# A change to a kernel

A Trainium2 kernel in raw Bass. Each change is traced through the code before it is run; then its result is given, and at the end why.

## The inputs

From the reference program:

~~~python
D_MODEL = 1024
BATCH = 1
SEQ = 256
DEPTH = 2
QBLK = 128
NORM_EPS = 1e-6
ROPE_BASE = 10000.0
MAX_POS_OFFSET = 4096
A_HEADS = 8
A_HEAD_DIM = 64
IDX_HEADS = 4
IDX_DIM = 64
DSA_TOPK = 256
A_WIDTH = A_HEADS * A_HEAD_DIM
B_HEADS = 4
B_QK_DIM = 64
B_V_DIM = 128
RET_CHUNK = 128
B_WIDTH = B_HEADS * B_V_DIM
C_HEADS = 4
C_QK_DIM = 64
C_V_DIM = 128
C_WIDTH = C_HEADS * C_V_DIM
D_HEADS = 8
D_NOPE_DIM = 64
D_ROPE_DIM = 32
D_V_DIM = 64
D_Q_LORA = 256
D_KV_LORA = 128
D_WIDTH = D_HEADS * D_V_DIM
EVEN_MIX_WIDTH = A_WIDTH + B_WIDTH
ODD_MIX_WIDTH = C_WIDTH + D_WIDTH
EVEN_WIDTHS = (A_WIDTH, A_WIDTH, A_WIDTH, A_WIDTH,
               IDX_HEADS * IDX_DIM, IDX_DIM, IDX_HEADS,
               B_HEADS * B_QK_DIM, B_HEADS * B_QK_DIM,
               B_WIDTH, B_WIDTH)
ODD_WIDTHS = (C_HEADS * 2 * C_QK_DIM, C_HEADS * 2 * C_QK_DIM,
              C_WIDTH, C_WIDTH,
              D_Q_LORA, D_KV_LORA, D_ROPE_DIM, D_WIDTH)
EVEN_IN = sum(EVEN_WIDTHS)
N_MEM = 256
def setup_inputs(seed=0):
    out = dict(first_inputs(seed))
    for name, value in second_inputs(seed + 1).items():
        if name != "x":
            out[name + "_2"] = value
    return out
def setup_inputs(seed=0):
    import zlib
    import numpy as np
    out = dict(_drawn_inputs(seed))
    spreads = {}
    factors = {'diff_subln': 4.51,
     'mla_q_norm': 8.0,
     'mla_kv_norm': 8.0,
     'a_cmp_pe_k_2': 8.0,
     'a_cmp_pe_v_2': 8.0,
     'b_w_mem_kv_2': 2.913,
     'ffn_conv_b_2': 8.0}
    for name, (base, spread) in spreads.items():
        noise = np.random.default_rng([zlib.crc32(name.encode()), seed]).standard_normal(out[name].shape)
        drawn = base * np.exp(spread * noise) if base else spread * noise
        out[name] = jnp.asarray(drawn.astype(out[name].dtype))
    for name, factor in factors.items():
        out[name] = (out[name] * factor).astype(out[name].dtype)
    return out
~~~

## The kernel

This version passes the check below. Parts that the changes do not touch are left out, as marked.

~~~python
import math
from contextlib import ExitStack
import numpy as np
import concourse.bass as bass
from concourse import mybir
F = mybir.dt.float32
R = mybir.dt.float32r
I32 = mybir.dt.int32
ALU = mybir.AluOpType
ACT = mybir.ActivationFunctionType
AX = mybir.AxisListType.X
P = 128
T = 256
# ... lines 14 to 25 left out
def span(start, n):
    return list(range(start, start + n))
def stream_plan():
# ... lines 29 to 31 left out
        plan.append(dict(name=name, key=key, layer=layer, cols=np.array(cols), kts=kts, split=split))
    def tiles(name, key, cols, layer=0, only=None):
        for t, c in enumerate(range(0, len(cols), P)):
            if only is None or t in only:
                unit(name, key, cols[c:c + P], K8, layer)
    def chunk(name, key, cols, kts=K8, layer=0, split=True):
        per = max(1, UNIT // len(cols))
        for a in range(0, len(kts), per):
            unit(name, key, cols, kts[a:a + per], layer, split)
    for z, nm in enumerate(("a", "b")):
        tiles(f"mk{z}", f"{nm}_w_mem_kv_2", span(0, 256))
    for z, nm in enumerate(("a", "b")):
        chunk(f"mv{z}", f"{nm}_w_mem_kv_2", span(256, 256))
    e = "w_in_even"
    chunk("e_av", e, span(1024, 512))
    tiles("e_idx", e, span(2048, 256) + span(2304, 64) + span(2368, 4))
    turned = []
    for base in (2372, 2628):
        for s in (0, 32):
            for h in range(4):
                turned += span(base + 64 * h + s, 32)
    tiles("e_rot", e, turned)
    chunk("e_bv", e, span(2884, 512))
    tiles("e_q", e, span(0, 512))
    tiles("e_k", e, span(512, 512))
    tiles("e_ag", e, span(1536, 512))
# ... lines 58 to 67 stand in the diff
    for c in (0, 512):
        unit("o_uq", "mla_w_uq", qcols[c:c + 512], [0, 1])
    kn, kv = [], []
    for h in range(8):
        kn += span(128 * h, 64)
        kv += span(128 * h + 64, 64)
    unit("o_ukv", "mla_w_ukv", kn + kv, [0])
    tiles("o_dg", o, span(2464, 512))
    tiles("o_k", o, span(512, 512))
    chunk("o_cg", o, span(1536, 512))
    chunk("o_out", "w_out_odd", span(0, DM), list(MIX_ORDER["o"]))
    a = "a_w_in_2"
    chunk("a_v", a, span(960, 64) + span(1088, 64) + span(1152, 36))
    tiles("a_c", a, span(768, 128) + span(896, 64) + span(1024, 64))
    tiles("a_qm", a, span(1188, 256))
    tiles("a_q", a, span(0, 768))
# ... lines 84 to 98 left out
    tiles("b_qm", "b_w_in_2", span(768, 256))
# ... lines 100 to 102 left out
        tiles("b_k", "shared_w_kv_2", span(0, 768), only=(t,))
        tiles("b_q", "b_w_in_2", span(0, 768), only=(t,))
# ... lines 105 to 142 left out
    ps = np.arange(P)
# ... lines 144 to 169 left out
class Engine:
# ... lines 171 to 176 left out
    def wait_ge(self, topic, *key):
        t = self.tally
        if t.sems is None:
            return
        v = t.at[topic, key] if key else t.count.get(topic, 0)
        if v > self.seen.get(topic, 0):
            self.i.wait_ge(t.sems[topic], v)
            self.seen[topic] = v
    def sig(self, topic, *key, by=1):
        self.tally.mark(topic, key, by)
        return (self.tally.sems[topic] if self.tally.sems else None), by
    def fill(self, bank, *emptied_by):
        for step in self.emptied.get(bank, ()):
            self.wait_ge(*step)
        self.emptied[bank] = emptied_by
def listed(text):
    return [tuple(int(w) if w.isdigit() else w for w in step.split()) for step in text.split(",")]
ORDER = dict(
# ... lines 195 to 209 left out
    even=dict(
# ... lines 211 to 235 left out
        T 1 1 0, T 1 1 1, lo 3, rt 0 1, lo 2, rt 0 2, lo 1, rt 1 0, lo 4, rt 1 1, lo 1, rt 1 2, lo 1, iw, sum e_rot 0, score 0, rt 2 0,
        sum e_rot 1, lo 3, sum e_rot 2, sum e_rot 3, score 1, top 0, top 1, lo 3, top 2, top 3, top 4, lo 1, sum e_q 0, top 5, lo 1,
        sum e_q 1, sum e_q 2, dec 0, top 6, dec 1, lo 2, sum e_k 0, top 7, dec 2, sum e_q 3, dec 3, topmask, lo 1, sum e_k 1, lo 2,
        rstat 0, sum e_k 2, sum e_k 3, rstat 1, rout 0, mask d0 0, brow, mask d0 1, sum e_ag 0, sum e_ag 1, lo 3, mask d1 0, mul d0,
        mask d1 1, rout 1, sum e_ag 2, sum e_ag 3, mask d2 0, mask d2 1, pt d0, mul d1, lo 1, mul d2, pt d1, gated d0, lo 1, outlo d0,
# ... lines 241 to 244 left out
        rope 0, rope 1, rope 2, rope 3, rroot 0, rroot 1, rms post0 0, rms pre1 0, rms post0 1, rms pre1 1""")),
    odd=dict(
        pe=listed("""
        chunk o_lora 0 0, clow o_lora 0 0, chunk o_lora 1 0, chunk o_v 0 0, clow o_lora 1 0, chunk o_lora 2 0, clow o_lora 2 0,
        chunk o_lora 3 0, clow o_lora 3 0, T 3 1 0, chunk o_v 1 0, T 3 1 1, chunk o_lora 0 1, clow o_lora 0 1, chunk o_lora 1 1,
# ... lines 250 to 256 stand in the diff
        clow o_cg 0 1, chunk o_cg 1 1, chunk o_cg 2 0, log x2, chunk o_cg 2 1, clow o_cg 1 1, clow o_cg 2 0, clow o_cg 2 1,
        chunk o_cg 3 0, clow o_cg 3 0, chunk o_cg 3 1, clow o_cg 3 1, turn x0 0, turn x1 0, proj o 0 0, plow o 0 0, proj o 1 0,
        turn x2 0, val x0, val x1, val x2, proj o 0 1, proj o 1 1, plow o 1 0, proj o 2 0, plow o 2 0, plow o 0 1, plow o 1 1,
        proj o 2 1, proj o 3 1, mix o 2, proj o 3 0, plow o 3 0, plow o 2 1, proj o 4 0, mix o 3, plow o 4 0, plow o 3 1, proj o 5 0,
# ... lines 261 to 267 stand in the diff
        exp x0 0, exp x0 1, exp x1 0, exp x1 1, hi 1, tbl 4, out l2, exp x2 0, exp x2 1, chunk o_cg 0, pt x0, hi 2, chunk o_cg 1, pt x1,
# ... lines 269 to 275 stand in the diff
        mask x1 0, mask x1 1, mul x0, mask x2 0, mask x2 1, mul x1, mul x2, lo 1, outlo l1, outlo l2, lo 3, fin x0, fin x1, fin x2,
        gate o 0, gate o 1, mix o 2, lo 2, mix o 3, lo 2, gain post1 0 0, gain post1 0 1, xw o 0 0, xw o 0 1, lo 2, T 5 0 0, T 5 0 1,
        gain post1 1 0, gain post1 1 1, xw o 1 0, xw o 1 1"""),
        pool=listed("""
        lora 0, lora 1, diff x0, diff x1, diff x2, rms post1 0, rms post1 1""")),
    nsa=dict(
        pe=listed("""
        chunk a_v 0 0, clow a_v 0 0, chunk a_v 1 0, clow a_v 1 0, T 5 1 0, T 5 1 1, chunk a_v 0 1, chunk a_v 1 1, clow a_v 0 1,
        clow a_v 1 1, tile a_c 0, tlow a_c 0, tile a_c 1, tlow a_c 1, tile a_qm 0, tlow a_qm 0, tile a_qm 1, tlow a_qm 1, w1 k 0, w1 k 1,
        w1 k 2, log m0, tile a_q 0, tile a_q 1, log m1, tlow a_q 0, tlow a_q 1, turn m0 0, turn m0 1, w1 k 3, w1 v 0, w1 v 1, w1 v 2,
        w1 v 3, log n0, tile a_q 2, tlow a_q 2, log n1, comp1, tile a_q 3, tlow a_q 3, turn m1 0, turn m1 1, log n2, val m0, comp3,
        tile a_q 4, tlow a_q 4, val m1, turn n0 0, turn n0 1, tile a_q 5, tlow a_q 5, turn n1 0, log n3, cmp, proj a 0 0, turn n1 1,
        turn n2 0, log n4, proj a 1 0, proj a 0 1, plow a 0 0, proj a 1 1, cmpt 0, turn n2 1, plow a 0 1, val n0, plow a 1 0, turn n3 0,
# ... lines 289 to 425 left out
def _build(nc, ctx, inp, out_dram, plan):
# ... lines 427 to 442 left out
    ident = sb("ident", [P, P])
# ... lines 444 to 457 left out
    ps = ctx.enter_context(nc.psum_tensor("ps", [P, 8, 512], F))
    brow = nc.dram_tensor("brow", [12, 16 * 392], F, kind="Internal").ap()
    decay = tb[:, 0:1536].rearrange("p (h n) -> p h n", h=4)
    rot = tb[:, 1536:2560].rearrange("p (k n) -> p k n", k=4)
# ... lines 462 to 468 left out
    half = [slice(0, 512), slice(512, 1024)]
# ... lines 470 to 473 left out
    l2lo = r2[:, 768:1536].rearrange("p (k n) -> p k n", k=3)
# ... lines 475 to 490 left out
    def st(key, n):
        if key not in stats:
            at = sum(m for _, m in stats.values())
# ... lines 494 to 497 left out
    A = Area()
    E = dict(qT=A.get(4, T), kT=A.get(4, T), iqT=A.get(2, T), ikT=A.get(T), iw=A.get(2, 4), av=A.get(2, 512),
             bv=A.get(2, 512), ag=A.get(4, T), pre=A.get(4, T), post=A.get(4, T), sc=A.get(384),
             dmask=A.get(384), rtmp=A.get(2, T), mx8=A.get(2, 8))
    E["bg"] = E["pre"].rearrange("p k n -> p (k n)").rearrange("p (q n) -> p q n", q=2)
    A = Area()
    O = dict(qT=A.get(4, T), kT=A.get(4, T), vv=A.get(2, 512), dg=A.get(4, T), qf=A.get(8, T),
# ... lines 505 to 510 stand in the diff
             vbd=A.get(4, 64), kcmp=A.get(32), pc=A.get(2, 384), pcT=A.get(2, 384), more=A.get(6, 512))
    N["hrow"] = N["pcT"].rearrange("p q n -> p (q n)")[:, 0:512]
    A = Area()
    M = dict(qT=A.get(6, T), kT=A.get(6, T), vv=A.get(2, 768), qmT=A.get(2, T), more=A.get(6, 512))
    A = Area()
    FFN = dict(apad=A.get(2, 2 * 258), cvt=A.get(2, 512), gf=A.get(2, 512), up0=A.get(2, 512), up=A.get(2, T))
    U, unit_name = {}, []
    for u, p in enumerate(plan):
        U.setdefault(p["name"], []).append(u)
        unit_name.append(p["name"])
    split_units = [u for u, p in enumerate(plan) if p["split"]]
    split_no = {u: j for j, u in enumerate(split_units)}
# ... lines 523 to 530 stand in the diff
        if name in TILED or (name[0:4] == "f_in" and name not in CHUNKED):
            return "lin", name, U[name].index(u)
        if name in ("o_uq", "o_ukv"):
            return "lin", name, (3 if name == "o_ukv" else 2 * U[name].index(u) + 1)
        if u == U[name][-1]:
            if name in CHUNKED:
                return "lin", name, 1
# ... lines 538 to 547 left out
    BANK = {}
    def in_turn(*what, n=3):
        for k, w in enumerate(what):
            BANK[w] = k % n
    def both(name):
        return [(name, 0), (name, 1)]
    def each(name):
# ... lines 555 to 561 stand in the diff
            *[(f"b_{z}", t) for t in (4, 5) for z in "kq"])
    groups = []
    def group(kind, q, sides, h0, n, at, W=None, z=0):
        g = Group(len(groups), kind, q, sides, P * (q + 1) if W is None else W, h0, n, at, z)
        g.m, g.l = st(f"m{g.g}", 2 * len(sides[0])), st(f"l{g.g}", 2 * len(sides[0]))
        groups.append(g)
# ... lines 568 to 632 left out
    def act_split(a, n):
        for u in split_units[a.split:a.split + n]:
# ... lines 635 to 638 left out
            a.i.activation(whi[:, j % NSPLIT, 0:n], raw[:, j % NRAW, 0:n], ACT.Copy).then_inc(*a.sig("hi", u))
# ... lines 640 to 644 left out
            d.i.tensor_tensor(wlo[:, j % NSPLIT, 0:n], raw[:, j % NRAW, 0:n], whi[:, j % NSPLIT, 0:n].bitcast(F), ALU.subtract).then_inc(*d.sig("lo", u))
            d.split += 1
    SOURCE = dict(m=0, e=1, o=3, a=5, f_in0=7, b=8, f_in1=10)
    MERGED = ("mk0", "mk1", "e_rot", "e_q", "e_k", "e_ag", "o_q", "o_dg", "o_k", "a_qm", "a_q", "b_qm", "b_k", "b_q")
    def ready(name, t):
        return "sum" if name in MERGED else "ev", name, t
# ... lines 651 to 660 stand in the diff
        b, m = BANK[name, t], len(plan[u]["cols"])
        p.fill(b, emptied_by(name, t))
        pe_keep(p, b, "tile", name, t)
        p.wait_ge("tlo", SOURCE[name[0]], 3)
        p.wait_ge("hi", u)
# ... lines 666 to 673 left out
    def pe_tile_low(p, name, t):
# ... lines 675 to 680 left out
        mm.then_inc(*p.sig("lin", name, t))
# ... lines 682 to 688 left out
    def act_half(a, name, t):
        dst, scale = home(name, t)
        a.wait_ge("lin", name, t)
        a.i.activation(dst, ps[:, BANK[name, t], T:2 * T], ACT.Copy, scale=scale).then_inc(*a.sig("half", name, t))
    def dve_sum(d, name, t):
        dst, scale = home(name, t)
        d.wait_ge("half", name, t)
        if scale == 1.0:
            d.i.tensor_tensor(dst, ps[:, BANK[name, t], 0:T], dst, ALU.add).then_inc(*d.sig("sum", name, t))
        else:
            d.i.scalar_tensor_tensor(dst, ps[:, BANK[name, t], 0:T], scale, dst, ALU.mult, ALU.add).then_inc(*d.sig("sum", name, t))
    def chunk_of(name, k, q):
        first = name[0:4] == "f_in"
        src = SOURCE[name[0:5] if first else name[0]]
        u, n = U[name][k], CHUNKED[name]
        return u, n, 4 + q if first else BANK[name, q], src, k * (UNIT // n), len(plan[u]["kts"])
# ... lines 705 to 711 stand in the diff
        for kl in range(nk):
            p.wait_ge("thi", src, 2 * q + (k0 + kl) // 4)
            p.i.matmul(ps[:, b, 0:n], thi[:, k0 + kl, q * P:q * P + P], wh[:, kl, :], start=k == 0 and kl == 0, stop=False)
        for kl in range(nk):
            p.wait_ge("tlo", src, 2 * q + (k0 + kl) // 4)
            p.i.matmul(ps[:, b, 0:n], tlo[:, k0 + kl, q * P:q * P + P], wh[:, kl, :], start=False, stop=False)
    def pe_chunk_low(p, name, k, q):
# ... lines 719 to 724 left out
        if final:
            mm.then_inc(*p.sig("lin", name, q))
# ... lines 727 to 772 left out
    def act_mix(a, s, i):
        hi, _, n = mixed(2 * i)
        a.wait_ge("mix_t", s, i)
        a.i.activation(hi[:, n:n + 2, :], ps[:, 6, :].rearrange("p (k n) -> p k n", k=2), ACT.Copy).then_inc(*a.sig("mix_hi", s, i))
    def dve_mix(d, s, i):
        hi, lo, n = mixed(2 * i)
# ... lines 779 to 787 left out
        hi, lo, k = mixed(n)
# ... lines 789 to 821 left out
    def act_seed_x(a, l, q, z):
        a.wait_ge("xw", "ab"[l], q, z)
        a.i.activation(ps[:, 2 * q + z, :], x[:, q, half[z]], ACT.Copy, scale=ALPHA).then_inc(*a.sig("seeded", l, q, z))
# ... lines 825 to 859 left out
    def pe_log(p, g):
# ... lines 861 to 864 left out
        if g.kind == "dsa":
            p.wait_ge(*ready("e_q", h1 // 2))
            p.wait_ge(*ready("e_k", h1 // 2))
        elif g.kind == "mla":
            p.wait_ge("evd", "o_uq", h1 // 2)
            p.wait_ge("ev", "o_ukv", 1)
            p.wait_ge("ev", "krep")
        elif g.kind == "diff":
            p.wait_ge(*ready("o_q", h1))
            p.wait_ge(*ready("o_k", h1))
        elif g.kind == "mem":
            p.wait_ge(*ready(("a_qm", "b_qm")[g.z], 1))
            p.wait_ge(*ready(f"mk{g.z}", 1))
        elif g.kind == "nsa":
            p.wait_ge(*ready("a_q", h1 // 2))
            p.wait_ge("ev", "a_c", 1)
        else:
            p.wait_ge(*ready("b_q", h1 // 2))
            p.wait_ge(*ready("b_k", h1 // 2))
# ... lines 884 to 887 left out
        mm.then_inc(*p.sig("log", g.g))
    def pe_turn(p, g, side):
        bank = g.turn_banks[(g.g + side) % len(g.turn_banks)]
# ... lines 891 to 896 left out
    def pe_val(p, g):
# ... lines 898 to 906 left out
        if g.kind == "dsa":
            p.wait_ge("ev", "e_av", 1)
        elif g.kind == "mla":
            p.wait_ge("evd", "o_ukv", 3)
        elif g.kind == "diff":
            p.wait_ge("ev", "o_v", 1)
# ... lines 913 to 961 left out
        for src, (hi, _) in out_tiles(s, g):
# ... lines 963 to 966 left out
        for src, (hi, lo) in out_tiles(s, g):
            last = d.i.tensor_tensor(lo, src, hi.bitcast(F), ALU.subtract)
        last.then_inc(*d.sig("out_lo", g.g))
    def dve_mask(d, g, s):
# ... lines 971 to 973 left out
        elif g.kind in ("nsa", "moba"):
# ... lines 975 to 983 left out
        d.wait_ge("log", g.g)
# ... lines 985 to 1004 left out
    def dve_scale(d, g):
# ... lines 1006 to 1010 left out
        if g.kind == "nsa":
# ... lines 1012 to 1014 left out
            d.i.tensor_tensor(l, l, gates, ALU.mult).then_inc(*d.sig("dve"))
            d.wait_ge("dve")
        for s in range(2):
            v = g.slots[s][:, 0:n * W].rearrange("p (c w) -> p c w", c=n)
            d.i.tensor_tensor(v, v, g.l[:, s * n:s * n + n].unsqueeze(2).to_broadcast([P, n, W]), ALU.mult).then_inc(*d.sig("mul", g.g, s))
    def dve_mul(d, g):
# ... lines 1021 to 1028 left out
        d.i.tensor_scalar(g.l[:, n:2 * n], g.l[:, n:2 * n], st("lam", 4)[:, 3:4], None, ALU.mult).then_inc(*d.sig("dve"))
# ... lines 1030 to 1038 left out
    def act_pt(a, g):
        n, bank = len(g.turned[0]) * g.W, g.turn_banks[g.g % len(g.turn_banks)]
# ... lines 1041 to 1045 left out
        a.i.activation(g.pts[0][:, 0:n], ps[:, bank, 0:n], ACT.Copy).then_inc(*a.sig("pt_act", g.g))
    def dve_pt(d, g):
        n, bank = len(g.turned[1]) * g.W, g.turn_banks[(g.g + 1) % len(g.turn_banks)]
# ... lines 1049 to 1069 left out
    def dve_gate(d, s, q):
        at, gate = (512, E["bg"]) if s == "e" else (0, O["cg"])
        if s == "e":
            d.wait_ge("ret_out", q)
            d.wait_ge("ev", "e_bg", q)
        else:
            d.wait_ge("ev", "o_cg", q)
            d.wait_ge("fin", diff[-1].g)
        v = rows[:, q, at:at + 512]
        d.i.tensor_tensor(v, v, gate[:, q, :], ALU.mult).then_inc(*d.sig("gated", s, q))
# ... lines 1080 to 1121 left out
    def dve_gained(d, key, q, n):
# ... lines 1123 to 1133 left out
        d.i.tensor_tensor(rows[:, q, half[n]], source, gain[:, half[n]], ALU.mult).then_inc(*d.sig("gained", key, q, n))
# ... lines 1135 to 1158 left out
    def dve_centre(d, s, q, n):
        gain = dve_vec(d, NORMS[s][0])
        d.wait_ge("var", s, q)
        d.i.scalar_tensor_tensor(rows[:, q, half[n]], ps[:, 2 * q + n, :], moments(s, q)[1][:, 0:1], gain[:, half[n]],
                                 ALU.subtract, ALU.mult).then_inc(*d.sig("normed", s, q, n))
    def dve_write(d, s, q, n):
# ... lines 1165 to 1167 left out
        d.i.scalar_tensor_tensor(x[:, q, half[n]], rows[:, q, half[n]], moments(s, q)[1][:, 1:2], shift[:, half[n]],
                                 ALU.mult, ALU.add).then_inc(*d.sig("xw", s, q, n))
    def pool_layer_norm(g, s, q):
        pool_root(g, moments(s, q)[1][:, 1:2], LN_EPS, (s, q), "var", s, q)
    def sp_start(s):
        s.i.dma_start(ident[:, :], inp["ident"]).then_inc(*s.sig("c_ident", "all", by=16))
# ... lines 1174 to 1191 left out
    def act_rotation(a, z):
# ... lines 1193 to 1195 left out
        a.i.activation(rot[:, 2 * z + 1, :], rr, ACT.Sin).then_inc(*a.sig("sin", z))
        a.wait_ge("cos_angle", z)
        a.i.activation(rot[:, 2 * z, :], ang, ACT.Sin).then_inc(*a.sig("cos", z))
# ... lines 1199 to 1206 left out
    def dve_rotation(d, z, k):
# ... lines 1208 to 1211 left out
        if k == 0 and z < 2:
# ... lines 1213 to 1215 left out
            d.i.tensor_scalar(ang, fpos, cols[:, z:z + 1], None, ALU.mult).then_inc(*d.sig("angle"))
            d.wait_ge("angle")
            d.i.tensor_scalar(kk, ang, 1.0 / (2 * math.pi), MAGIC, ALU.mult, ALU.add).then_inc(*d.sig("angle"))
            d.wait_ge("angle")
            d.i.tensor_scalar(kk, kk, MAGIC, None, ALU.subtract).then_inc(*d.sig("angle"))
        elif k == 1:
            for n, c in enumerate((C1, C2, C3)):
                d.wait_ge("angle")
                d.i.scalar_tensor_tensor(rr, kk, -c, rr if n else ang, ALU.mult, ALU.add).then_inc(*d.sig("angle"))
            d.wait_ge("angle")
            d.i.tensor_scalar(rr, rr, 3.1415925, -3.1415925, ALU.min, ALU.max).then_inc(*d.sig("turned_angle", z))
        elif k == 2:
            d.wait_ge("abs", z)
            d.i.tensor_scalar(ang, ang, -1.0, math.pi / 2, ALU.mult, ALU.add).then_inc(*d.sig("cos_angle", z))
        else:
            d.wait_ge("cos", 1)
            d.i.tensor_scalar(rot[:, 3, :], rot[:, 3, :], cols[:, 2:3], None, ALU.mult).then_inc(*d.sig("rot", 0))
            d.wait_ge("rot", 0)
            for o, y in ((64, 2), (96, 3)):
                d.i.tensor_copy(csr[o:o + 32, :], rot[o:o + 32, y, :]).then_inc(*d.sig("rot", o))
# ... lines 1236 to 1254 left out
        elif what in ("proj", "plow"):
# ... lines 1256 to 1316 left out
    def dve_start(d):
        d.i.memset(pt[:, 0, 0:P], 1.0).then_inc(*d.sig("ones", 0))
        for what, *a in steps("start", "dve"):
            if what == "quarters":
                d.wait_ge("c_ident", "all")
                d.i.tensor_reduce(quarters[:, :], ident[:, :].rearrange("p (g n) -> p n g", g=4), AX, ALU.add).then_inc(*d.sig("quarters", 0))
            elif what == "vm":
                name, q = a
                d.wait_ge("lin", name, q)
                d.i.tensor_copy(vm[:, int(name[2]), q, :], ps[:, BANK[name, q], 0:256]).then_inc(*d.sig("evd", name, q))
# ... lines 1327 to 1334 left out
    def pe_even(p):
        for what, *a in steps("even", "pe"):
            if what == "iw":
                p.wait_ge("ev", "e_idx", 2)
# ... lines 1339 to 1342 left out
            elif what == "score":
                q, W = a[0], P * (a[0] + 1)
                p.wait_ge("ev", "e_idx", 2)
# ... lines 1346 to 1352 left out
            elif what == "retv":
                h = a[0]
                slot, c = sm[:, 4 + h % 2, :], slice(h * P, h * P + P)
                if h == 0:
                    p.wait_ge("ev", "e_bv", 1)
# ... lines 1358 to 1382 left out
    def act_even(a):
        for what, *k in steps("even", "act"):
            if what == "tile":
                name, t = k
                b = BANK[name, t]
                a.wait_ge("lin", name, t)
                if name == "e_idx" and t == 2:
                    a.i.activation(E["rtmp"][0:4, 0, :], ps[64:68, b, 0:T], ACT.Copy, scale=0.0625).then_inc(*a.sig("ev", name, "iw"))
                    a.i.activation(E["ikT"][0:64, :], ps[0:64, b, 0:T], ACT.Copy).then_inc(*a.sig("ev", name, "even"))
                    a.i.activation(E["ikT"][64:128, :], ps[0:64, b, 0:T], ACT.Copy).then_inc(*a.sig("ev", name, t))
                else:
                    a.i.activation(E["iqT"][:, t, :], ps[:, b, 0:T], ACT.Copy).then_inc(*a.sig("ev", name, t))
            elif what == "chunk":
                name, q = k
                a.wait_ge("lin", name, q)
# ... lines 1398 to 1406 left out
            elif what == "silu":
                a.wait_ge(*ready("e_ag", 3))
# ... lines 1409 to 1417 left out
    def dve_even(d):
# ... lines 1419 to 1421 left out
        for what, *a in steps("even", "dve"):
# ... lines 1423 to 1425 left out
            elif what == "score":
# ... lines 1427 to 1429 left out
                for h in range(4):
                    d.wait_ge("relu", q, h % 2)
                    d.wait_ge("tk")
                    d.i.scalar_tensor_tensor(work[q], sm[:, 2 * q + h % 2, (h // 2) * W:(h // 2) * W + W], E["iw"][:, q, h:h + 1],
                                             msk[q] if h == 0 else work[q], ALU.mult, ALU.add).then_inc(*d.sig("tk"))
# ... lines 1435 to 1441 left out
            elif what == "topmask":
                for q in range(2):
                    d.wait_ge("tk")
                    d.i.tensor_scalar(mask[q], work[q], -2e38, NEG, ALU.is_gt, ALU.mult).then_inc(*d.sig("tk"))
# ... lines 1446 to 1452 left out
            elif what == "dec":
# ... lines 1454 to 1459 left out
                d.i.tensor_tensor(sm[:, 4 + k % 2, 0:384], ps[:, 4 + k % 2, 0:384], decay[:, k, :], ALU.mult).then_inc(*d.sig("decayed", k))
# ... lines 1461 to 1486 left out
    def pool_even(g):
        for what, *a in steps("even", "pool"):
# ... lines 1489 to 1493 left out
            elif what == "rope":
                z, y = a[0] // 2, a[0] % 2
                if a[0] == 0:
                    g.wait_ge(*ready("e_rot", 3))
                    g.wait_ge("iwT", 0)
                    g.wait_ge("rot", 0)
                x1, x2 = E["pre"][:, 2 * z, :], E["pre"][:, 2 * z + 1, :]
                c1, c2 = (rot[:, 0, :], rot[:, 1, :]) if y == 0 else (rot[:, 1, :], rot[:, 0, :])
                if a[0]:
                    g.wait_ge("rope", a[0] - 1)
                g.i.tensor_tensor(E["rtmp"][:, 0, :], x1, c1, ALU.mult).then_inc(*g.sig("rope_half"))
                g.i.tensor_tensor(E["rtmp"][:, 1, :], x2, c2, ALU.mult).then_inc(*g.sig("rope_half"))
                g.wait_ge("rope_half")
                g.i.tensor_tensor(E["post"][:, 2 * z + y, :], E["rtmp"][:, 0, :], E["rtmp"][:, 1, :], ALU.add if y else ALU.subtract
                                  ).then_inc(*g.sig("rope", a[0]))
    def pe_odd(p):
# ... lines 1510 to 1517 stand in the diff
            elif what == "uq":
                i = a[0]
                u, b = U["o_uq"][i // 2], BANK["o_uq", i]
                wh, wl = weights(u)
                p.wait_ge("hi", u)
                p.wait_ge("l2lo", 1)
                p.fill(b, ("ev", "o_uq", i), ("evd", "o_uq", i))
                for t in range(2):
                    o, c = ps[:, b, t * T:t * T + T], slice((i % 2 * 2 + t) * P, (i % 2 * 2 + t) * P + P)
                    for k in range(2):
                        p.i.matmul(o, wh[:, k, c], l2hi[:, k, :], start=k == 0, stop=False)
                        p.i.matmul(o, wh[:, k, c], l2lo[:, k, :], start=False, stop=False)
# ... lines 1530 to 1532 left out
                mm.then_inc(*p.sig("lin", "o_uq", i))
            elif what == "ukv":
# ... lines 1535 to 1539 left out
                p.wait_ge("l2lo", 1)
# ... lines 1541 to 1552 left out
                mm.then_inc(*p.sig("lin", "o_ukv", i))
            else:
                pe_common(p, what, a)
    def act_odd(a):
        for what, *k in steps("odd", "act"):
            if what == "tbl":
                j = k[0]
                a.wait_ge("rot", 96)
                a.wait_ge("kr", 2)
# ... lines 1562 to 1564 left out
            elif what == "krep":
                a.wait_ge("l2t", 1)
                a.wait_ge("brow_w", 0)
                a.wait_ge("kr", 2)
                a.i.activation(O["kf"][64:128, :, :], O["kr"][64:128, :].unsqueeze(1).to_broadcast([64, 8, T]), ACT.Copy
                               ).then_inc(*a.sig("ev", "krep"))
            elif what == "lora":
                y = k[0]
                a.wait_ge("lin", "o_lora", y)
                for z, (c, n) in enumerate(((0, 256), (256, 128))):
# ... lines 1575 to 1580 stand in the diff
                if name == "o_cg":
                    a.wait_ge("log", mla[-1].g)
                a.i.activation(O["vv" if name == "o_v" else name[2:]][:, q, :], ps[:, BANK[name, q], :],
                               ACT.Copy if name == "o_v" else ACT.Silu).then_inc(*a.sig("ev", name, q))
            elif what == "lam":
                a.wait_ge("lam", "b")
                a.i.activation(st("lam", 4)[:, 0:2], st("lam", 4)[:, 0:2], ACT.Exp).then_inc(*a.sig("lam_exp", 0))
            elif what == "l2":
                q = k[0]
                a.wait_ge("l2t", q)
                a.i.activation(l2hi[:, :, q * P:q * P + P], ps[:, 4 + q, 0:384].rearrange("p (k n) -> p k n", k=3), ACT.Copy
                               ).then_inc(*a.sig("l2hi", q))
            elif what == "uq":
                i = k[0]
                a.wait_ge("lin", "o_uq", i)
                a.i.activation(O["qf"][0:64, 2 * i:2 * i + 2, :], ps[0:64, BANK["o_uq", i], :].rearrange("p (t n) -> p t n", t=2), ACT.Copy
                               ).then_inc(*a.sig("ev", "o_uq", i))
            elif what == "ukv":
                i = k[0]
                pv = ps[:, BANK["o_ukv", i], :].rearrange("p (t n) -> p t n", t=2)
                a.wait_ge("lin", "o_ukv", i)
                a.wait_ge("brow_w", 0)
                a.i.activation(O["kf"][0:64, 4 * i:4 * i + 4:2, :], pv[0:64, :, :], ACT.Copy).then_inc(*a.sig("ev", "o_ukv", "even", i))
                a.i.activation(O["kf"][0:64, 4 * i + 1:4 * i + 4:2, :], pv[64:128, :, :], ACT.Copy).then_inc(*a.sig("ev", "o_ukv", i))
            elif what == "silu":
                a.wait_ge(*ready("o_dg", 3))
                a.i.activation(O["dg"], O["dg"], ACT.Silu).then_inc(*a.sig("silu", "mla"))
# ... lines 1608 to 1615 left out
    def dve_odd(d):
        lam = st("lam", 4)
        for what, *k in steps("odd", "dve"):
            if what == "lora":
                q = k[0]
                ss = st(f"lora{q}", 2)
                d.wait_ge("c_odd", "all")
                d.wait_ge("root", "lora", q)
                for z, (c, n) in enumerate(((0, 256), (256, 128))):
                    y = d.i.scalar_tensor_tensor(O["lrows"][:, q, c:c + n], ps[:, BANK["o_lora", q], c:c + n], ss[:, z:z + 1],
# ... lines 1626 to 1635 stand in the diff
                i = k[0]
                d.wait_ge("lin", "o_uq", i)
                d.i.tensor_tensor(O["qf"][64:128, 2 * i:2 * i + 2, :], ps[64:128, BANK["o_uq", i], :].rearrange("p (t n) -> p t n", t=2),
                                  csr[64:128, :].unsqueeze(1).to_broadcast([64, 2, T]), ALU.mult).then_inc(*d.sig("evd", "o_uq", i))
            elif what == "dv":
                q = k[0]
                d.wait_ge("lin", "o_ukv", 2 + q)
                d.i.tensor_copy(O["dv"][:, q, :], ps[:, BANK["o_ukv", 2 + q], :]).then_inc(*d.sig("evd", "o_ukv", 2 + q))
            elif what == "lam" and k[0] == 0:
                d.wait_ge("c_odd", "all")
                d.i.tensor_scalar(subln, subln, 1.0 - LAM_INIT, None, ALU.mult).then_inc(*d.sig("lam", "subln"))
                for z in range(2):
                    d.i.tensor_tensor(lamb[:, 128 * z:128 * z + 64], lamp[:, z, 0, :], lamp[:, z, 1, :], ALU.mult).then_inc(*d.sig("lam", "a", z))
# ... lines 1649 to 1657 left out
            elif what == "l2":
# ... lines 1659 to 1661 left out
                d.i.tensor_tensor(l2lo[:, :, c], ps[:, 4 + q, 0:384].rearrange("p (k n) -> p k n", k=3), l2hi[:, :, c].bitcast(F),
                                  ALU.subtract).then_inc(*d.sig("l2lo", q))
# ... lines 1664 to 1680 left out
    def pe_nsa(p):
        for what, *a in steps("nsa", "pe"):
# ... lines 1683 to 1701 left out
            elif what == "comp3":
# ... lines 1703 to 1709 left out
                mm.then_inc(*p.sig("kc", 0))
            elif what == "cmp":
                p.wait_ge(*ready("a_q", 5))
# ... lines 1713 to 1728 left out
    def act_nsa(a):
        for what, *k in steps("nsa", "act"):
            if what == "tile" and k[0] == "a_c":
                t = k[1]
                pv = ps[:, BANK["a_c", t], 0:T]
                a.wait_ge("lin", "a_c", t)
# ... lines 1735 to 1743 left out
                last.then_inc(*a.sig("ev", "a_c", t))
            elif what == "gte":
                q = k[0]
                a.wait_ge("evd", "a_v", q)
                a.i.activation(N["gte"][:, q, :], ps[:, BANK["a_v", q], 128:164], ACT.Exp, scale=-1.0).then_inc(*a.sig("ev", "a_v", q))
            elif what == "comp0":
                a.wait_ge("w1", U["a_w1v"][-1])
                a.i.activation(N["hrow"], ps[:, 2, :], ACT.Copy).then_inc(*a.sig("hidr", 0))
# ... lines 1752 to 1760 left out
            elif what == "cmpt":
                q = k[0]
                a.wait_ge("pcTt", q)
                a.i.activation(N["pcT"][:, q, :], ps[:, 7, 0:384], ACT.Copy).then_inc(*a.sig("pcT", q))
# ... lines 1765 to 1768 left out
    def dve_nsa(d):
        for what, *k in steps("nsa", "dve"):
            if what == "vsw":
                q = k[0]
                d.wait_ge("lin", "a_v", q)
                d.i.tensor_copy(N["vsw"][:, q, :], ps[:, BANK["a_v", q], 0:128]).then_inc(*d.sig("evd", "a_v", q))
# ... lines 1775 to 1780 left out
            elif what == "blocks":
                d.wait_ge("c_nsa", "all")
                d.wait_ge("zero", 0)
                d.wait_ge("ev", "a_c", 0)
# ... lines 1785 to 1790 left out
            elif what == "comp2":
                d.wait_ge("hid", 0)
                d.wait_ge("zero", 1)
                for c in range(2):
                    d.i.tensor_copy(N["hrep"][:, c, :].rearrange("p (r n) -> p r n", r=4)[:, :, 0:15],
                                    N["hid"][:, 2 + c, 0:15].unsqueeze(1).to_broadcast([P, 4, 15])).then_inc(*d.sig("hrep", c))
            elif what == "comp3":
                d.wait_ge("kc", 0)
# ... lines 1799 to 1804 left out
            elif what == "cmp":
# ... lines 1806 to 1817 left out
                d.i.tensor_tensor(lg, lg, m.unsqueeze(2).to_broadcast([P, 24, 15]), ALU.subtract).then_inc(*d.sig("cmp_less", 0))
            elif what == "cmp2":
# ... lines 1820 to 1836 left out
                d.i.tensor_tensor(l3, l3, N["gte"][:, :, 0:36:3], ALU.mult).then_inc(*d.sig("dve"))
                d.wait_ge("dve")
                d.i.tensor_tensor(lg, lg, l.unsqueeze(2).to_broadcast([P, 24, 15]), ALU.mult).then_inc(*d.sig("pc", 0))
# ... lines 1840 to 1853 left out
    def pe_ffn(p, l):
        for what, *a in steps(f"ffn{l}", "pe"):
            if what == "jt":
                p.fill(6, ("apad_lo", l, 0))
                p.fill(7, ("gf", l, 0))
                for q in range(2):
                    p.wait_ge("up0", l, q)
# ... lines 1861 to 1864 left out
            elif what == "up":
# ... lines 1866 to 1869 left out
                p.wait_ge("tlo", SOURCE[f"f_in{l}"], 3)
# ... lines 1871 to 1873 left out
            elif what == "ulow":
# ... lines 1875 to 1881 left out
                mm.then_inc(*p.sig("lin", name, t))
# ... lines 1883 to 1910 left out
    def act_apad(a, l, j):
        if j == 0:
            a.wait_ge("jt", l)
        else:
            a.wait_ge("lin", f"f_in{l}_{j}", 1)
# ... lines 1916 to 1920 left out
        a.i.activation(apad(j), src, ACT.Copy).then_inc(*a.sig("apad_lo", l, j))
# ... lines 1922 to 1925 left out
    def act_ffn(a, l):
        for what, *k in steps(f"ffn{l}", "act"):
            if what == "seed":
                act_seed_x(a, *k)
            elif what == "up0":
                q = k[1]
                a.wait_ge("lin", f"f_in{l}_0", q)
                a.i.activation(FFN["up0"][:, q, :], ps[:, 4 + q, :], ACT.Copy).then_inc(*a.sig("up0", l, q))
            elif what == "apad":
                act_apad(a, *k)
            elif what == "gate":
                j = k[1]
                a.wait_ge("lin", f"f_in{l}_{j}", 3)
                if j > 1:
                    a.wait_ge("gf", l, j - 1)
                a.i.activation(FFN["up"], ps[:, 6:8, T:2 * T], ACT.Copy).then_inc(*a.sig("up_lo", l, j))
# ... lines 1942 to 1945 left out
            elif what == "ghi":
# ... lines 1947 to 1950 left out
                a.i.activation(ghi[:, j % 2, :], FFN["gf"][:, j % 2, :], ACT.Copy).then_inc(*a.sig("ghi", l, j))
            else:
                act_common(a, what, k)
    def dve_conv(d, l, j, t):
# ... lines 1955 to 1959 left out
        d.i.tensor_scalar(o, ap_[:, t, 2:258], cw[:, 2:3], cw[:, 3:4], ALU.mult, ALU.add).then_inc(*d.sig("dve"))
        d.wait_ge("dve")
        d.i.scalar_tensor_tensor(o, ap_[:, t, 1:257], cw[:, 1:2], o, ALU.mult, ALU.add).then_inc(*d.sig("dve"))
        d.wait_ge("dve")
        d.i.scalar_tensor_tensor(o, ap_[:, t, 0:256], cw[:, 0:1], o, ALU.mult, ALU.add).then_inc(*d.sig("conv", l, j, t))
# ... lines 1965 to 2000 left out
    def act_moba(a):
        for what, *k in steps("moba", "act"):
            if what == "chunk":
                name, q = k
                c, n = (0, 512) if name == "b_v0" else (512, 256)
                a.wait_ge("lin", name, q)
                a.i.activation(M["vv"][:, q, c:c + n], ps[:, BANK[name, q], 0:n], ACT.Copy).then_inc(*a.sig("ev", name, q))
# ... lines 2008 to 2052 left out
    def sp_program(s):
        sp_start(s)
        sp_loads(s, split_units[12:])
        for q in range(2):
            for n in range(2):
                s.wait_ge("xw", "f1", q, n)
                s.i.dma_start(out_dram[q * P:q * P + P, half[n]], x[:, q, half[n]]).then_inc(*s.sig("stored", q, n, by=16))
# ... lines 2060 to 2117 left out
~~~

## The check

Each version is built for the chip and then run in the instruction-level simulator with its race detector on. The run must end, and the outputs must be finite and agree with the reference within bounds. A version can fail by a data race, a semaphore race, a deadlock, NaN or inf, wrong values, a read of memory that it has not written, or a refusal by the build. The simulator fills memory that was never written with NaN and refuses most reads of bytes that still belong to an earlier tile.

## Change 1, to the kernel above

~~~diff
--- before.py
+++ after.py
@@ -58,10 +58,9 @@
     chunk("e_bg", e, span(3396, 512))
     chunk("e_out", "w_out_even", span(0, DM), list(MIX_ORDER["e"]))
     o = "w_in_odd"
-    chunk("o_lora", o, span(2048, 384))
+    chunk("o_lora", o, span(2048, 384) + span(2432, 32))
     chunk("o_v", o, span(1024, 512))
     tiles("o_q", o, span(0, 512))
-    tiles("o_kr", o, span(2432, 32) * 2 + (span(2448, 16) + span(2432, 16)) * 2)
     qcols = []
     for h in range(8):
         qcols += span(96 * h, 96) + span(96 * h + 80, 16) + span(96 * h + 64, 16)
@@ -250,7 +249,7 @@
         chunk o_lora 2 1, chunk o_lora 3 1, clow o_lora 1 1, clow o_lora 2 1, clow o_lora 3 1, chunk o_v 2 0, clow o_v 0 0, clow o_v 1 0,
         chunk o_v 0 1, chunk o_v 1 1, chunk o_v 2 1, clow o_v 2 0, clow o_v 0 1, clow o_v 1 1, clow o_v 2 1, chunk o_v 3 0, clow o_v 3 0,
         chunk o_v 3 1, l2 0, l2 1, tile o_q 0, clow o_v 3 1, tlow o_q 0, tile o_q 1, tlow o_q 1, tile o_q 2, tlow o_q 2, tile o_q 3,
-        tlow o_q 3, tile o_kr 0, tlow o_kr 0, uq 0, uq 1, uq 2, uq 3, ukv 0, ukv 1, ukv 2, ukv 3, log l0, tile o_dg 0, tlow o_dg 0,
+        tlow o_q 3, uq 0, uq 1, uq 2, uq 3, ukv 0, ukv 1, ukv 2, ukv 3, log l0, tile o_dg 0, tlow o_dg 0,
         log l1, tile o_dg 1, tile o_dg 2, turn l0 0, turn l0 1, log l2, tlow o_dg 1, tlow o_dg 2, tile o_dg 3, tlow o_dg 3, tile o_k 0,
         tlow o_k 0, val l0, turn l1 0, turn l1 1, tile o_k 1, tlow o_k 1, tile o_k 2, turn l2 0, turn l2 1, tlow o_k 2, val l1,
         tile o_k 3, tlow o_k 3, val l2, log x0, chunk o_cg 0 0, chunk o_cg 1 0, chunk o_cg 0 1, clow o_cg 0 0, log x1, clow o_cg 1 0,
@@ -261,7 +260,7 @@
         proj o 6 0, plow o 5 0, plow o 6 0, proj o 7 0, proj o 4 1, proj o 5 1, plow o 4 1, plow o 5 1, proj o 6 1, T 5 0 0, T 5 0 1,
         plow o 6 1, proj o 7 1"""),
         act=listed("""
-        T 3 1 0, T 3 1 1, lora 0, hi 1, lora 1, hi 3, chunk o_v 0, hi 2, chunk o_v 1, hi 1, l2 0, l2 1, half o_q 0, hi 1, half o_q 1,
+        T 3 1 0, T 3 1 1, lora 0, hi 1, lora 1, hi 3, chunk o_v 0, hi 2, chunk o_v 1, l2 0, l2 1, half o_q 0, hi 1, half o_q 1,
         hi 1, half o_q 2, hi 1, half o_q 3, hi 3, uq 0, krep, uq 1, uq 2, uq 3, ukv 0, ukv 1, hi 2, tbl 0, tbl 1, exp l0 0, exp l0 1,
         hi 1, exp l1 0, exp l1 1, half o_dg 0, vec 3, pt l0, half o_dg 1, hi 3, half o_dg 2, half o_dg 3, hi 1, exp l2 0, exp l2 1,
         pt l1, half o_k 0, silu o, hi 2, half o_k 1, pt l2, out l0, lam, half o_k 2, half o_k 3, hi 1, tbl 2, tbl 3, out l1, hi 1,
@@ -269,7 +268,7 @@
         pt x2, sqd x0, sqd x1, sqd x2, hi 2, mix o 2, vec 4, hi 2, mix o 3, tbl 5, tbl 6, w1load 0, w1load 1, sq post1 0 0, sq post1 0 1,
         hi 2, tbl 7, T 5 0 0, T 5 0 1, sq post1 1 0, sq post1 1 1, w1load 2, hi 1, w1load 3"""),
         dve=listed("""
-        T 3 1 0, T 3 1 1, lo 2, lora 0, lo 3, lora 1, lo 4, l2 0, lo 1, sum o_q 0, sum o_q 1, lo 1, sum o_q 2, lo 1, l2 1, sum o_q 3,
+        T 3 1 0, T 3 1 1, lo 2, lora 0, lo 3, lora 1, lo 3, l2 0, lo 1, sum o_q 0, sum o_q 1, lo 1, sum o_q 2, lo 1, l2 1, sum o_q 3,
         lo 1, kr, uq 0, uq 1, uq 2, uq 3, lo 1, dv 0, lo 1, dv 1, mask l0 0, mask l0 1, lo 2, mask l1 0, mask l1 1, mul l0, lam 0, pt l0,
         sum o_dg 0, lo 1, mul l1, mask l2 0, sum o_dg 1, lo 1, mask l2 1, sum o_dg 2, sum o_dg 3, lo 1, mul l2, pt l1, sum o_k 0, lo 2,
         gated l0, lo 2, sum o_k 1, pt l2, sum o_k 2, gated l1, lam 1, sum o_k 3, outlo l0, mask x0 0, mask x0 1, lo 1, gated l2,
@@ -505,6 +504,7 @@
              kr=A.get(T), dv=A.get(2, 512), ltmp=A.get(T), kf=A.get(8, T))
     O["cg"] = O["qf"][:, 0:4, :].rearrange("p k n -> p (k n)").rearrange("p (q n) -> p q n", q=2)
     O["lrows"] = O["kf"][:, 0:3, :].rearrange("p a n -> p (a n)").rearrange("p (a n) -> p a n", a=2)
+    O["krows"] = O["kf"][:, 3, :].rearrange("p (a n) -> p a n", a=2)
     A = Area()
     N = dict(qT=A.get(6, T), qmT=A.get(2, T), kc2=A.get(T), vc2=A.get(T), kk=A.get(2, T), vsw=A.get(2, 128),
              gte=A.get(2, 36), blk=A.get(2, 16, 32), hid=A.get(4, 16), hrep=A.get(2, 128),
@@ -523,8 +523,8 @@
     w1_units = [u for u, p in enumerate(plan) if not p["split"]]
     w1_bufs = [N["more"][:, 2 * k:2 * k + 2, :].rearrange("p a n -> p (a n)") for k in range(3)]
     w1_bufs += [sm[:, 4:6, :].rearrange("p a n -> p (a n)"), rows[:, 0, :], rows[:, 1, :]]
-    TILED = ("mk0", "mk1", "e_idx", "e_rot", "e_q", "e_k", "e_ag", "o_q", "o_kr", "o_dg", "o_k", "a_c", "a_qm", "a_q", "b_qm", "b_k", "b_q")
-    CHUNKED = dict(mv0=256, mv1=256, e_av=512, e_bv=512, e_bg=512, o_lora=384, o_v=512, o_cg=512,
+    TILED = ("mk0", "mk1", "e_idx", "e_rot", "e_q", "e_k", "e_ag", "o_q", "o_dg", "o_k", "a_c", "a_qm", "a_q", "b_qm", "b_k", "b_q")
+    CHUNKED = dict(mv0=256, mv1=256, e_av=512, e_bv=512, e_bg=512, o_lora=416, o_v=512, o_cg=512,
                    a_v=164, b_v0=512, b_v1=256, f_in0_0=512, f_in1_0=512)
     def used(u):
         name = unit_name[u]
@@ -555,7 +555,7 @@
         return [(name, t) for t in range(len(U[name]))]
     in_turn(*each("mk0"), *each("mk1"), *both("mv0"), *both("mv1"))
     in_turn(*both("e_av"), *each("e_idx"), *each("e_rot"), *both("e_bv"), *each("e_q"), *each("e_k"), *each("e_ag"), *both("e_bg"))
-    in_turn(*both("o_lora"), *both("o_v"), *each("o_q"), *each("o_kr"), *[("o_uq", i) for i in range(4)],
+    in_turn(*both("o_lora"), *both("o_v"), *each("o_q"), *[("o_uq", i) for i in range(4)],
             *[("o_ukv", i) for i in range(4)], *each("o_dg"), *each("o_k"), *both("o_cg"))
     in_turn(*both("a_v"), *each("a_c"), *each("a_qm"), *each("a_q"), n=2)
     in_turn(*both("b_v0"), *each("b_qm"), *[(f"b_{z}", t) for t in range(4) for z in "kq"], *both("b_v1"),
@@ -651,10 +651,6 @@
     def emptied_by(name, t):
         if name[0:2] == "mv":
             return "evd", name, t
-        if name == "o_kr":
-            return "kr", 1
-        if name == "o_lora":
-            return "lora", t
         return ready(name, t)
     def pe_tile(p, name, t):
         u = U[name][t]
@@ -705,7 +701,12 @@
     def pe_chunk(p, name, k, q):
         u, n, b, src, k0, nk = chunk_of(name, k, q)
         if k == 0:
-            p.fill(b, ("up0", int(name[4]), q) if name[0:4] == "f_in" else emptied_by(name, q))
+            if name[0:4] == "f_in":
+                p.fill(b, ("up0", int(name[4]), q))
+            elif name == "o_lora":
+                p.fill(b, ("lora", q), ("krows", q))
+            else:
+                p.fill(b, emptied_by(name, q))
             pe_keep(p, b, "chunk", name, q)
         p.wait_ge("hi", u)
         wh, _ = weights(u)
@@ -1510,8 +1511,10 @@
         for what, *a in steps("odd", "pe"):
             if what == "l2":
                 q = a[0]
+                p.fill(4 + q, ("l2lo", q), ("kr", 1))
+                p.wait_ge("krows", q)
+                p.i.transpose(ps[:, 4 + q, 3 * P:4 * P], O["krows"][:, q, :], ident[:, :])
                 p.wait_ge("lora", q)
-                p.fill(4 + q, ("l2lo", q))
                 for z in range(3):
                     t = p.i.transpose(ps[:, 4 + q, z * P:z * P + P], O["lrows"][:, q, z * P:z * P + P], ident[:, :])
                 t.then_inc(*p.sig("l2t", q))
@@ -1575,6 +1578,11 @@
                     sq = a.i.activation(O["lrows"][:, y, c:c + n], ps[:, BANK["o_lora", y], c:c + n], ACT.Square, scale=n ** -0.5,
                                         accum_out=st(f"lora{y}", 2)[:, z:z + 1])
                 sq.then_inc(*a.sig("sq", "lora", y))
+                for to, c, n in ((0, 384, 32), (64, 400, 16), (80, 384, 16)):
+                    kc = a.i.activation(O["krows"][:, y, to:to + 64].rearrange("p (z n) -> p z n", z=2)[:, :, 0:n] if n == 32 else
+                                        O["krows"][:, y, 64:128].rearrange("p (z n) -> p z n", z=2)[:, :, to - 64:to - 48],
+                                        ps[:, BANK["o_lora", y], c:c + n].unsqueeze(1).to_broadcast([P, 2, n]), ACT.Copy)
+                kc.then_inc(*a.sig("krows", y))
             elif what == "chunk":
                 name, q = k
                 a.wait_ge("lin", name, q)
@@ -1626,10 +1634,10 @@
                                                  qkvn[:, c:c + n], ALU.mult, ALU.mult)
                 y.then_inc(*d.sig("lora", q))
             elif what == "kr":
-                b = BANK["o_kr", 0]
-                d.wait_ge("lin", "o_kr", 0)
-                d.i.tensor_tensor(O["kr"][0:64, :], ps[0:64, b, 0:T], rot[0:64, 2, :], ALU.mult).then_inc(*d.sig("kr", 0))
-                d.i.tensor_tensor(O["ltmp"][0:64, :], ps[64:128, b, 0:T], rot[64:128, 3, :], ALU.mult).then_inc(*d.sig("kr", 1))
+                two = [v.rearrange("p (q n) -> p q n", q=2) for v in (O["kr"][0:64, :], rot[0:64, 2, :], O["ltmp"][0:64, :], rot[64:128, 3, :])]
+                d.wait_ge("l2t", 1)
+                d.i.tensor_tensor(two[0], ps[0:64, 4:6, 3 * P:4 * P], two[1], ALU.mult).then_inc(*d.sig("kr", 0))
+                d.i.tensor_tensor(two[2], ps[64:128, 4:6, 3 * P:4 * P], two[3], ALU.mult).then_inc(*d.sig("kr", 1))
                 d.wait_ge("kr", 1)
                 d.i.tensor_tensor(O["kr"][64:128, :], O["kr"][0:64, :], O["ltmp"][0:64, :], ALU.add).then_inc(*d.sig("kr", 2))
             elif what == "uq":
~~~

### Trace

1. The diff, hunk by hunk.
- Plan: `o_lora` grows from 384 to 416 columns, and the unit `o_kr` goes.
- PE list: `tile o_kr 0, tlow o_kr 0` go.
- ACT list: one `hi 1` before `l2 0` goes.
- DVE list: `lo 4` becomes `lo 3`.
- `O["krows"]` is a view of `kf[:, 3, :]`.
- `TILED` and `in_turn` drop `o_kr`, so banks from `o_uq` on shift by one; `CHUNKED` sets `o_lora` to 416.
- `emptied_by` and `pe_chunk`: the `o_lora` bank is emptied by `lora` and `krows`.
- PE `l2`: a fourth transpose goes into columns 384:512 of bank 4+q, and the fill names `kr 1`.
- ACT `lora`: three copies and the new topic `krows`.
- DVE `kr`: reads banks 4:6 instead of the `o_kr` bank.

2. Does 416 change the number of units? Width 384 gives four units over eight k-tiles and width 512 also gives four, while a 128-column tile holds all eight, so UNIT is 1024 by these counts. 1024 // 416 = 2, so there are still four units, and `k * (UNIT // n)` is 0, 2, 4, 6. A unit holds 832 values per partition, below 1024. The output `ps[:, b, 0:416]` is 1664 bytes, inside one 2 KiB bank.

3. Can the shorter split lists starve the PE? Let s be the number of odd units already split by ACT at entry. In the old list `ukv 0` on ACT needs the unit with index 15, the 16th. Before it come 1+3+2+1+1+1+1+3 = 13 splits, so the passing code has s ≥ 3. In the new list six splits stand before `half o_q 0`, which needs the ninth unit, so s ≥ 3 suffices. `half o_q 3` needs 12 with s+9, the same bound. `ukv 0` now needs 15 with s+12, again the same.

4. On DVE, with s' for the same count: the old `uq 3` needs the 15th unit after 13 splits, so s' ≥ 2. The new list has nine splits before `sum o_q 1`, which needs ten, and eleven before `sum o_q 3`, which needs twelve, so s' ≥ 1 suffices. For units after the removed one, the ring reaches back to the same unit or an earlier one. No starvation follows.

5. Do the shifted banks close a cycle? `o_uq` takes 2, 0, 1, 2; `o_ukv` 0, 1, 2, 0; `o_dg` 1, 2, 0, 1; `o_k` 2, 0, 1, 2; `o_cg` 0, 1. `uq 0` now waits for the sum of `o_q 1`, `uq 1` for `o_q 2`, `uq 2` for `o_q 3`. From `uq 3` on, the predecessor is the item three earlier, as before.

6. The far end is different: if `proj` for row block q uses banks 2q and 2q+1, as `ps[:, 2 * q + z, :]` elsewhere suggests, `proj o 0 0` now also waits for `o_cg 1` in bank 1. ACT reaches `chunk o_cg 1` after `pt x0, hi 2`. `turn x0 0` stands before `proj o 0 0` on the PE. Formerly `proj o 0 1` waited for the same evacuation, and only after it could the first output unit be released, so `hi 2` could not depend on that release. No cycle.

7. Are all columns of `krows` written? For `to=0`, columns 0:32 and 32:64 receive 384:416. For `to=64`, the view `[:, :, 0:16]` over 64:128 fills 64:80 and 96:112 from 400:416. For `to=80`, `[:, :, 16:32]` fills 80:96 and 112:128 from 384:400. That equals the old column list, 2432 twice and then 2448/2432 twice. All 128 columns are written, for y = 0 and 1.

8. Does `krows` overlap anything live? `lrows` uses 768 floats of `kf[:, 0:3]`, and `krows` uses the next 256. With `A.get` sizes packed as printed, `kf` starts at 7680, so `krows` covers 8448:8704 over E's `dmask`, 8328:8712. `lrows` ends at 8448 and already covers the start of `dmask`. The even masks precede the layer output that feeds `T 3` and `o_lora`, so their use lies behind `wait_ge("lin", "o_lora", y)`. Later writes to `kf` come from `krep`, which waits for `l2t 1`, and from `ukv`, whose matmuls follow on the PE. The `krows` transpose precedes the marked transpose, and the Trainium skill's TensorE page states that MATMULs start and complete in program order.

9. Is the transpose complete before it is read? Transpose q puts krows column c on partition c and token P·q+j at bank 4+q, column 384+j. `kr` waits for `l2t 1`, which covers both banks. `ps[0:64, 4:6, 384:512]` is [64, 2, 128], as are the views of `rot` and the outputs. Each instruction has one PSUM input and one SBUF input, which is legal on VectorE. An fp32 transpose that clears bits leaves the other columns' data in place, by the PSUM page.

10. Do ACT `l2` and DVE `kr` meet in bank 4 or 5? On DVE, `l2 0` and `l2 1` stand before `kr`, and the `l2lo` step uses `l2hi`, so ACT's reads are over. The next fill of these banks waits for `l2lo q` and for `kr 1`, which covers both PSUM-reading multiplies.

11. Is the `o_lora` bank released correctly? ACT's copies end in `krows`, DVE's products in `lora`, and the fill names both. `krows` is only on the last of three copies, but ACT is strict FIFO and the existing `sq` signal has the same shape over two. `l2` waits for `krows` q before its transpose.

12. Can ACT's copies and DVE `lora` read one bank together? ACT marks `sq`, then issues the copies from `ps[:, BANK["o_lora", y], 384:416]`. The pool root follows `sq`, and DVE reads columns 0:384 of the same bank after `root`. DVE does not wait for `krows`, so nothing orders these reads. The PSUM page counts read against read in one bank and quadrant as a collision on silicon.

13. Does the check object to that? No bytes are written by either access, so there is no value to race on. In the passing code `uq` has ACT reading partitions 0:64 and DVE reading 64:128 of one bank, both waiting only for `lin`; there the quadrants differ, so it rules out only a check of reads by whole bank. Whether the detector tests reads by quadrant is not shown. In time, three copies of 64, 32 and 32 elements run while the pool root is computed, and DVE starts only after it; the root's code is left out.

14. Does `kr` stall a neighbour? ACT `krep` waits for `kr 2`; DVE reaches `kr` after `sum o_q 3`, whose `half` stands earlier on ACT. `uq 0` on DVE follows `kr`, and no step of `kr` waits for `uq`. It closes.

15. The values, counts, banks and waits hold. The riskiest new access is ACT's read of the `o_lora` bank beside DVE's `lora`: it is a read against a read at disjoint columns, both covered at reuse by `p.fill(b, ("lora", q), ("krows", q))`. It stays the one possible fault, as a bank conflict. The forecast is a pass, with that doubt.

Verdict before the run: it passes the check (chance of passing: 62 in 100).

### Result

The version failed with a data race.

~~~text
PsumBankConflict: PSUM bank conflict (core 0): DVE READ(ps) and the earlier Activation READ(ps) both use PSUM bank 0, partitions 0-31, and nothing orders them: the earlier instruction is Activation instruction #152 and engine DVE is only synchronized with Activation instructions through #149.
Prior Instruction I-6068 : ACT Activation out=[dt.float32@arena_set+8528:[[9728, 128], [32, 2], [1, 16]]] in=[dt.float32@ps_set+384:[[4096, 128], [0, 2], [1, 16]], 0, 1, 0] func=ActivationFunctionType.Copy  update:S[s_krows]++1
Current Instruction I-7754 : DVE TensorScalarPtr wait:S[s_root]>=9 out=[dt.float32@arena_set+7680:[[9728, 128], [1, 256]]] in=[dt.float32@ps_set:[[4096, 128], [1, 256]], dt.float32@stat_set+284:[[1024, 128], [1, 1]], dt.float32@bc_set+128:[[512, 128], [1, 256]]] op0=AluOpType.mult reverse0=False op1=AluOpType.mult reverse1=False apply_transpose=False is_tensor_scalar_addr=False is_scalar_tensor_tensor=True is_tensor_tensor_scan=False negate_second_output=False 
~~~

## Trying a fix

Step 12 found it: ACT #152, the `to=80` copy into `krows`, reads bank 0 while DVE's `lora 0` product, released by `s_root` >= 9 and synchronized only through #149, reads it too. DVE needs `krows` q before both products; the same wait covers bank 1.

~~~diff
--- before.py
+++ after.py
@@ -1630,4 +1630,5 @@
                 d.wait_ge("c_odd", "all")
                 d.wait_ge("root", "lora", q)
+                d.wait_ge("krows", q)
                 for z, (c, n) in enumerate(((0, 256), (256, 128))):
                     y = d.i.scalar_tensor_tensor(O["lrows"][:, q, c:c + n], ps[:, BANK["o_lora", q], c:c + n], ss[:, z:z + 1],
~~~

With the wait, all three ACT copies of row block q end before DVE reads that bank. ACT issues them right after `sq` and waits for nothing from DVE, so no cycle arises. The topic already exists and no count changes. What remains is a second fault hidden behind the first, in the new column block of banks 4 and 5 or in the shifted banks; the printed waits there hold, so a pass is likely. Chance of passing: 84 in 100.

The patched version passed the check.

The pass confirms that the missing wait was the fault and that the shifted banks and the fourth transpose hold under the check; the patched version was not run on a chip. The wait cures the fault with no more order than these two readers need. Issuing the copies before the squares, so that `sq` covers them, would be another place to mend; that was not run.

## Why change 1 failed

The rule is on the Trainium skill's PSUM page: two engines may not access one bank and 32-partition quadrant unordered, reads against reads included, even at disjoint columns. Before the change ACT's squares were its only reads of this bank in the step, and `d.wait_ge("root", "lora", q)` ordered them. On a chip the failing version could raise `PSUM_COLLISION` and return wrong data, if the reads overlap in time.

The trace in hindsight. Step 12 found the exact pair and cited the page: "DVE does not wait for `krows`, so nothing orders these reads." Step 13 then let it go with "No bytes are written by either access, so there is no value to race on". That has no force against a bank rule, which counts accesses and not values. Its timing remark about the pool root is no order either, since an order between two engines needs a wait. Its own comparison with `uq`, where ACT reads partitions 0:64 and DVE 64:128, fits a rule by quadrant and should have raised the suspicion.

Step 15 says that the waits hold, which is false: the wait between these two readers was missing. It leaned on the reuse protection by `p.fill`, but that orders PE's next write behind each reader and leaves the readers unordered against each other.

Step 4 is short in one count: `uq 3` on DVE follows 12 splits and needs the 14th unit, so s' ≥ 2, not 1. The old list already required that, so its conclusion of no starvation stands.

To carry over. When a change adds a ScalarE read of a PSUM bank after the signal that VectorE's reader depends on, check that VectorE waits for the new read too: on one bank and quadrant, reads by two engines still need an order, even at disjoint columns.
